# A change to a kernel

A Trainium2 kernel in Tile. Each change is traced through the code before it is run; then its result is given, and at the end why.

## The inputs

From the reference program:

~~~python
D_MODEL = 1024
BATCH = 1
SEQ = 1024
DEPTH = 1
DEC_BATCH = 8
DEC_SEQ = 8
PAST_LEN = 8192
PAGE_SIZE = 128
EPS = 1e-6
POOL_WINDOWS = (2, 4, 8, 16)
N_POOL_GROUPS = len(POOL_WINDOWS)
D_POOL = D_MODEL // 2
POOL_GROUP = D_POOL // N_POOL_GROUPS
POOL_BUF = max(POOL_WINDOWS) - 1
SSM_EXPAND = 2
D_INNER = SSM_EXPAND * D_MODEL
HEAD_DIM = 64
N_HEADS = D_INNER // HEAD_DIM
N_BC_GROUPS = 4
HEADS_PER_GROUP = N_HEADS // N_BC_GROUPS
D_STATE = 128
CONV_W = 4
D_XBC = D_INNER + 2 * N_BC_GROUPS * D_STATE
CHUNK = 128
N_BRANCH = 2
SPLITS = (D_POOL, 2 * D_POOL, 2 * D_POOL + D_INNER, 2 * D_POOL + D_INNER + D_XBC,
          2 * D_POOL + D_INNER + D_XBC + N_HEADS)
IN_COLS = 2 * D_POOL + D_INNER + D_XBC + N_HEADS + N_BRANCH * D_MODEL
kernel_name = "pool_ssd_gated_hybrid_step"
_drawn_inputs = setup_inputs
def setup_inputs(seed: int = 0) -> dict:
    key = jax.random.key(seed)
    ks = jax.random.split(key, 24)
    nrm = lambda k, shape, s: jax.random.normal(k, shape, jnp.float32) * s
    dt0 = jnp.exp(jax.random.uniform(ks[13], (DEPTH, N_HEADS), jnp.float32, np.log(1e-3), np.log(1e-1)))
    return {
        "x_prompt": nrm(ks[0], (BATCH, SEQ, D_MODEL), 1.0),
        "x_sample": nrm(ks[1], (DEC_BATCH, DEC_SEQ, D_MODEL), 1.0),
        "state_pool": nrm(ks[2], (DEPTH, DEC_BATCH, POOL_BUF, D_POOL), 1.0),
        "state_conv": nrm(ks[3], (DEPTH, DEC_BATCH, CONV_W - 1, D_XBC), 1.0),
        "state_ssm": nrm(ks[4], (DEPTH, DEC_BATCH, N_HEADS, HEAD_DIM, D_STATE), 0.5),
        "c_prompt": nrm(ks[5], (BATCH, D_MODEL), 1.0),
        "c_sample": nrm(ks[6], (DEC_BATCH, D_MODEL), 1.0),
        "w_ada": nrm(ks[7], (DEPTH, D_MODEL, 3 * D_MODEL), 0.5 * D_MODEL ** -0.5),
        "b_ada": nrm(ks[8], (DEPTH, 3 * D_MODEL), 0.02),
        "norm_g": 1.0 + nrm(ks[9], (DEPTH, D_MODEL), 0.05),
        "w_in": nrm(ks[10], (DEPTH, D_MODEL, IN_COLS), D_MODEL ** -0.5),
        "conv_w": nrm(ks[11], (DEPTH, CONV_W, D_XBC), CONV_W ** -0.5),
        "conv_b": nrm(ks[12], (DEPTH, D_XBC), 0.02),
        "dt_bias": dt0 + jnp.log(-jnp.expm1(-dt0)),
        "a_log": jnp.log(jax.random.uniform(ks[14], (DEPTH, N_HEADS), jnp.float32, 1.0, 16.0)),
        "d_skip": 1.0 + nrm(ks[15], (DEPTH, N_HEADS), 0.1),
        "ssm_norm_g": 1.0 + nrm(ks[16], (DEPTH, D_INNER), 0.05),
        "pool_w": nrm(ks[17], (DEPTH, N_POOL_GROUPS, POOL_GROUP, POOL_GROUP), POOL_GROUP ** -0.5),
        "pool_scale": 1.0 + nrm(ks[18], (DEPTH, D_POOL), 0.1),
        "w_pool_out": nrm(ks[19], (DEPTH, D_POOL, D_MODEL), D_POOL ** -0.5),
        "w_ssm_out": nrm(ks[20], (DEPTH, D_INNER, D_MODEL), D_INNER ** -0.5),
        "w_o": nrm(ks[21], (DEPTH, D_MODEL, D_MODEL), D_MODEL ** -0.5),
        "final_g": 1.0 + nrm(ks[22], (D_MODEL,), 0.05),
    }
def setup_inputs(seed=0):
    import zlib
    import numpy as np
    out = dict(_drawn_inputs(seed))
    spreads = {}
    factors = {'d_skip': 8.0, 'ssm_norm_g': 7.011, 'pool_scale': 5.987}
    for name, (base, spread) in spreads.items():
        noise = np.random.default_rng([zlib.crc32(name.encode()), seed]).standard_normal(out[name].shape)
        drawn = base * np.exp(spread * noise) if base else spread * noise
        out[name] = __import__('jax').numpy.asarray(drawn.astype(out[name].dtype))
    for name, factor in factors.items():
        out[name] = (out[name] * factor).astype(out[name].dtype)
    return out
~~~

## The kernel

This version passes the check below. Parts that the changes do not touch are left out, as marked.

~~~python
from contextlib import ExitStack
import concourse.bass as bass
import concourse.tile as tile
from concourse import mybir
from concourse.masks import make_identity
from concourse._compat import with_exitstack
F32 = mybir.dt.float32
F32R = mybir.dt.float32r
AF = mybir.ActivationFunctionType
ALU = mybir.AluOpType
PSUM = bass.MemoryType.PSUM
DRAM = bass.MemoryType.DRAM
PRI = 0
PRIO = 2000
PW = (1,)
RAW = 3
TCKW = dict(schedule_with_timeline_sim=True)
P = 128
D = 1024
KT = D // P
SEQ = 1024
NB = 8
NS = 64
T = SEQ + NS
DI = 2048
NH = 32
NG = 4
DP = 512
DX = 3072
CH = 128
NC = SEQ // CH
EPS = 1e-6
C_UP, C_ZP, C_Z, C_X, C_DT, C_G = 0, 512, 1024, 3072, 6144, 6176
XG = (2, 5, 9)
BLK = tuple((a * 128, min(b * 128, 1088) - a * 128) for a, b in zip((0,) + XG, XG))
# ... lines 36 to 42 stand in the diff
    x_prompt, x_sample, state_pool, state_conv, state_ssm, c, vecs, late, w_ada, b_ada, w_gate, w_in, w_dt,
    a_log, pool_w, w_pool_out, w_ssm_out, w_o, final_g,
    y_prompt, y_sample, new_pool_p, new_conv, new_ssm_p, new_pool_s, new_ssm_s,
):
    nc = tc.nc
    uid = [0]
    def nm(s):
        uid[0] += 1
        return f"{s}_{uid[0]}"
    cp = ctx.enter_context(tc.tile_pool(name="cp", bufs=1))
    wp = ctx.enter_context(tc.tile_pool(name="wp", bufs=3))
    sm = ctx.enter_context(tc.tile_pool(name="sm", bufs=2))
    dr = ctx.enter_context(tc.tile_pool(name="dr", bufs=1, space=DRAM))
    psA = ctx.enter_context(tc.tile_pool(name="psA", bufs=3, space=PSUM))
    psB = ctx.enter_context(tc.tile_pool(name="psB", bufs=4, space=PSUM))
    psC = ctx.enter_context(tc.tile_pool(name="psC", bufs=1, space=PSUM))
    kept = []
    def open_(name, bufs, side="left"):
        cm = tc.tile_pool(name=name, bufs=bufs, side=side, reuse_waits="tile")
        kept.append(cm)
        return cm.__enter__()
    def close(n=1):
        for _ in range(n):
            kept.pop().__exit__(None, None, None)
    hp = open_("hp", 8)
    hs = open_("hs", 3)
    pa = open_("pa", 1)
    right = tc.tile_pool(name="tf", bufs=1, side="right", reuse_waits="tile")
    tfp = right.__enter__()
    def G(shape=(P, T), dt=F32):
        return hp.tile(list(shape), dt, tag="G", name=nm("G"), bufs=8)
    def R(shape=(P, T), dt=F32):
        return hs.tile(list(shape), dt, tag="R", name=nm("R"), bufs=3)
    def Y4(pool, dt=F32R):
        return pool.tile([P, 4, T], dt, tag="Y", name=nm("Y"), bufs=2)
    def PB():
        return psB.tile([P, 512], F32, tag="ps", name=nm("ps"))
    def PA():
        return psA.tile([P, 512], F32, tag="mm", name=nm("mm"))
    def PC():
        return psC.tile([P, 512], F32, tag="pc", name=nm("pc"))
    def const(shape, name, dt=F32):
        return cp.tile(shape, dt, tag=name, name=name)
    load = nc.sync.dma_start
    store_ = nc.scalar.dma_start
    mm = nc.tensor.matmul
    act = nc.scalar.activation
    V = nc.vector
    ones = const([P, P], "ones")
    nc.gpsimd.memset(ones, 1.0)
    ident = const([P, P], "ident")
    make_identity(nc, ident)
    blk = const([NS, NB], "blk")
    nc.gpsimd.memset(blk, 1.0)
    nc.gpsimd.affine_select(blk, blk, [[-8, NB]], ALU.is_ge, 0.0, base=0, channel_multiplier=1)
    nc.gpsimd.affine_select(blk, blk, [[8, NB]], ALU.is_ge, 0.0, base=7, channel_multiplier=-1)
    eps = const([P, 1], "eps")
    nc.gpsimd.memset(eps, EPS)
    rc = const([P, 15], "rc")
    for t in range(15):
        nc.gpsimd.memset(rc[:, t:t + 1], 1.0 / (t + 1))
    c9 = R([P, KT, NB + 1])
    store_(c9, c)
    act(rc[:, 0:1], eps, AF.Silu)
    nc.gpsimd.memset(rc[:, 0:1], 1.0)
    xs_ = R([P, D])
    scT = const([P, KT, 32], "scT")
    nc.gpsimd.memset(scT, 0.0)
    vT = const([P, 44], "vT")
    pscl = vT[:, 40:44]
    def w_tile(dt=F32R):
        return wp.tile([P, 2, 4, P], dt, tag="w", name=nm("w"), bufs=4)
    def wtiles():
        t = w_tile()
        return t[:, 0], t[:, 1]
    def split(raw, kept=None, ncols=P, eng=None):
        hi, lo = wtiles()
        ins = act(hi[:, :, :ncols], raw[:, :, :ncols], AF.Copy)
        if kept is not None:
            kept.append(ins.ins)
        (eng or nc.gpsimd).tensor_tensor(lo[:, :, :ncols], raw[:, :, :ncols], hi[:, :, :ncols].bitcast(F32), ALU.subtract)
# ... lines 124 to 194 left out
    acs_d, acS_d, E_d, dts_d = dram("acs_d", [NC, NH, P]), dram("acS_d", [NB, NH, 8]), dram("E_d", [NH, NS]), dram("dts_d", [P, T])
# ... lines 196 to 200 left out
    xbc_d = [dram(f"xbc{g}", [NC, P, 6, P]) for g in range(NG)]
# ... lines 202 to 211 left out
    def splits():
# ... lines 213 to 222 left out
        def halve(n):
            (hi, raw), gain = (raws[n][:, t] for t in range(2)), jobs[n][1]
            hi = hi.bitcast(F32R)
            with tc.issue_after(paced()):
                if gain is not None:
                    for k in range(4):
                        act(raw[:, k], raw[:, k], AF.Copy, scale=vT[:, gain + k:gain + k + 1])
                act(hi, raw, AF.Copy)
            nc.gpsimd.tensor_tensor(raw.bitcast(F32R), raw, hi.bitcast(F32), ALU.subtract)
# ... lines 232 to 260 left out
    def pair_w(c0, c1, pri, second, apart=False):
        def run():
# ... lines 263 to 273 left out
            def diff(dst, x, y, op=ALU.subtract, eng=V):
                with tc.high_priority(pri):
                    eng.tensor_tensor(dst, x, y, op)
            def steps():
                t3, t2 = raw_(), raw_()
                diff(t3, b22, b12)
                yield
                diff(t2, t3, b11, ALU.add)
                if second:
                    t4 = raw_()
                    add(b21)
                    add(t2)
                    add(t3)
                    diff(t4, t2, b21, eng=nc.gpsimd)
# ... lines 288 to 294 left out
                add(t2)
# ... lines 296 to 300 left out
                diff(t2, t2, b21, eng=nc.gpsimd)
                add(t2)
                add(b22)
                yield
            def apart_():
                t3, t2 = raw_(), raw_()
                fine["n1"] = lambda: add(b21)
                fine["nt3"] = lambda: diff(t3, b22, b12)
                fine["nt2"] = lambda: diff(t2, t3, b11, ALU.add)
                fine["n2"] = lambda: add(t2)
                fine["nd"] = lambda: diff(b12, b12, b11)
                def rest():
                    t4 = raw_()
                    add(t3)
                    diff(t4, t2, b21, eng=nc.gpsimd)
# ... lines 316 to 335 left out
    def strassen(w, d0, d1, second=False):
# ... lines 337 to 366 left out
        product(w[4], a_part(1, 1), out(d0, HF, u3, u3, ALU.subtract))
# ... lines 368 to 419 left out
    CW_ = SEQ + 3 + 11 * NB
# ... lines 421 to 426 left out
    def u_unit(gi):
# ... lines 428 to 434 left out
        up = GA([P, CW_])
        us = small([P, NB, 23], "us", 1)
        def done(o, n, comb, buf):
            e = min(o + n, SEQ) - o
            comb(up[:, 15 + o:15 + o + e], 0, e)
# ... lines 440 to 442 left out
        V.memset(up[:, 0:15], 0.0)
# ... lines 444 to 448 left out
        act(u15[:, 0:15], up[:, SEQ:SEQ + 15], AF.Copy)
        store_(new_pool_p[gi], u15[:, 0:15])
        yield
        a, av = up, us
# ... lines 453 to 465 left out
        V.scalar_tensor_tensor(d[:, :SEQ], a[:, 15:15 + SEQ], 1.0 / wn, up[:, 15:15 + SEQ], ALU.mult, ALU.subtract)
        e = sm.tile([P, 15], F32, tag="edge", name=nm("edge"), bufs=1)
        nc.gpsimd.tensor_tensor(e[:, :wn - 1], a[:, 15:15 + wn - 1], rc[:, :wn - 1], ALU.mult)
        nc.gpsimd.tensor_tensor(d[:, :wn - 1], e[:, :wn - 1], up[:, 15:15 + wn - 1], ALU.subtract)
        yield 1
        V.scalar_tensor_tensor(d[:, SEQ:].rearrange("p (b t) -> p b t", t=8), av[:, :, 15:], 1.0 / wn,
                               us[:, :, 15:], ALU.mult, ALU.subtract)
        yield 1
        y = up[:, :T]
        for o, n in BLK:
            ps = PB()
            mm(ps[:, :n], pwt, d[:, o:o + n], start=True, stop=True)
            act(y[:, o:o + n], ps[:, :n], AF.Copy, scale=pscl[:, gi:gi + 1])
# ... lines 479 to 498 left out
    ORDER1 = """
# ... lines 500 to 505 left out
        h0.0 h0.1 lo1.0.V turn2.6 ada1.0 ada1.2 t0.0.A l0.0.V t0.1.A ta2.0.A pr0.0 h1.0 t2.0 l0.1.V
        t1.0.A h2.0 warm1 pr0.1 out2.3 t2.1 out2.6 l1.0.V ada1.4 ada1.6 mr1 h1.1 ta2.1.V t1.1.A
        l2.0.V pr1.0 l1.1.V h2.1 end1 pr2.0 md1 pr1.1 ta2.3.V l2.1.V pr2.1 ada2.0 h0.3 h1.2
        ada2.2 h0.2 t0.3.V t2.3 ada2.4 h2.3 t0.2.A t1.2.V l1.2.V l2.3.V ada2.6 h1.3 hi1.1 pr1.2
        l0.2.V l0.3.V t1.3.V mr2 end2 ta2.2.A lo1.1.V t2.2 pr0.2 md2 hi0.1 ta2.4.A t2.4 h0.5
        l1.3.V pr0.3 lo0.1.V pr1.3 ada3.0 h1.4 t0.5.V ada3.2 h2.2 h1.5 h2.4 t1.4.V ada3.4 l2.2.V
        h0.4 ada3.6 pr2.2 mr3 dwd t0.4.A l0.5.G t1.5.A end3 pr2.3 l0.4.V wh0 md3 h0.7
        ta2.5.A t2.5 l1.4.V h1.7 h2.5 h0.6 l2.4.V h1.6 l1.5.V pr2.4 wl0.V pr0.4 tc.V t0.7.V
        l2.5.V sgt ca1.V ca0.V cb0.V pr0.5 s1h1 m0.0 pr1.4 u0.0 t0.6.A cc0.V ta2.7.A pr1.5
        tb.V wh1 wl1.V l0.6.V t1.7.A t1.6.A l0.7.V m0.1 l1.6.V u0.1 ce0.V wh4 pr0.6 l1.7.V
        s1h0 pr0.7 pr1.6 s4h0 cb1.V wl4.V t2.6 t2.7 cc1.V m1.0 s1l0.V ta2.6.A pr1.7 sg0.1
# ... lines 517 to 525 left out
    def first():
# ... lines 527 to 539 left out
        def minus(dst, x, y, e, op=ALU.subtract):
# ... lines 541 to 552 left out
        def root(g):
            a, b = tiles[g][0], tiles[g][-1] + 1
            act(rs[:, a:b], ss[:, a:b], AF.Sqrt, bias=eps, scale=1.0 / D)
        def unit(g, e):
# ... lines 557 to 560 left out
            for i in tiles[g]:
# ... lines 562 to 565 left out
                else:
                    act(d, ident[:, :n], AF.Copy, scale=rs[:, i:i + 1])
# ... lines 568 to 621 left out
        def md_(p):
            a, b = PARTS[p]
            pv = give(("end", p))[:, :P].rearrange("p (j b) -> p j b", j=4)
            for s in (1, 0):
                m = slice(8 * s + a, 8 * s + b)
                V.tensor_tensor(md[:, m], pv[:, 2 * s:2 * s + 2, 0:9],
                                vT[:, m].unsqueeze(2).to_broadcast([P, 2, 9]), ALU.add)
                if s:
                    V.tensor_tensor(md[:, m], md[:, m],
                                    vT[:, 16 + a:16 + b].unsqueeze(2).to_broadcast([P, 2, 9]), ALU.mult)
# ... lines 632 to 634 left out
        def h(b, k):
# ... lines 636 to 638 left out
            if b < 2:
                act(hh_[k][:, o:o + w], tf[k][:, o:o + w], AF.Identity, scale=md[:, 8 + k, 0:1], bias=md[:, k, 0:1])
            else:
                act(hh_[k][:, o:o + w], tf[k][:, o:o + w], AF.Copy)
        def scaled(b, k, eg):
# ... lines 644 to 646 left out
            if eg == "A":
                act(t, t, AF.Identity, scale=sc, bias=sh)
            else:
                V.tensor_scalar(t, t, sc, sh, ALU.mult, ALU.add)
        def t_(b, k, eg="V"):
# ... lines 652 to 655 left out
            V.tensor_tensor(ts_, ts_, md[:, 8 + k, 1:9].unsqueeze(2).to_broadcast([P, NB, 8]), ALU.mult)
            V.tensor_tensor(ts_, ts_, md[:, k, 1:9].unsqueeze(2).to_broadcast([P, NB, 8]), ALU.add)
# ... lines 658 to 707 left out
        def dUo(s):
            c = HF + s * SB
            act(tf[4][:, c:c + SB], give(("dt", "U", s))[:, :SB], AF.Identity, bias=dtb[:, 0:1])
# ... lines 711 to 762 left out
        def bw(n):
            return {"b11": lambda: cols[0][:, 0:4], "b21": lambda: cols[0][:, 4:8], "b12": lambda: cols[1][:, 0:4],
                    "b22": lambda: cols[1][:, 4:8], "t2": lambda: diffs["t2"], "t3": lambda: diffs["t3"]}[n]()
# ... lines 766 to 768 left out
        def t2(e):
            diffs["t2"] = raw_()
            minus(bw("t2"), bw("t3"), bw("b11"), e, ALU.add)
        def d21(e):
            minus(bw("b21"), bw("t2"), bw("b21"), e)
        def d12(e):
            minus(bw("b12"), bw("b12"), bw("b11"), e)
        WS = ("b11", "b21", "b21", "t2", "t3", "b12", "b22")
# ... lines 777 to 795 left out
        def u(i, s):
# ... lines 797 to 805 left out
            elif i == 5:
                V.tensor_tensor(sums["c2"][:, s], sums["s1"][:, s], p, ALU.add)
                V.tensor_tensor(sums["u2"][:, s], sums["u2"][:, s], p, ALU.add)
                V.tensor_tensor(sums["u3"][:, s], sums["s1"][:, s], sums["u3"][:, s], ALU.subtract)
# ... lines 810 to 858 left out
        calls.update(tb=t2, tc=t3)
# ... lines 860 to 877 left out
    def conv_unit(mc, g, row):
# ... lines 879 to 898 left out
        act(d[:, :n], rp[:, 0:n], AF.Identity, scale=cvT[:, mc:mc + 1], bias=cvT[:, 96 + mc:97 + mc])
# ... lines 900 to 913 left out
    def dt_end():
        nc.gpsimd.memset(mask, 1.0)
        nc.gpsimd.affine_select(mask, mask, [[1, P]], ALU.is_ge, 0.0, base=0, channel_multiplier=-1)
        nc.gpsimd.memset(maskS, 1.0)
        nc.gpsimd.affine_select(maskS, maskS, [[8, NB], [1, 8]], ALU.is_ge, 0.0, base=0, channel_multiplier=-1)
        nc.gpsimd.affine_select(maskS, maskS, [[-8, NB], [0, 8]], ALU.is_ge, 0.0, base=0, channel_multiplier=1)
        nc.gpsimd.tensor_copy(blkS.rearrange("p (b i) -> p b i", i=8), blk.unsqueeze(2).to_broadcast([NS, NB, 8]))
# ... lines 921 to 928 left out
        def tmp(tag, bufs):
            return sp.tile([P, 512], F32, tag=tag, name=nm(tag), bufs=bufs)[:, :F]
        yield
        yield
        yield
        x = tmp("xd", 2)
        for c0 in (0, 4, 8):
            ps = PB()
            if c0 == 8:
                V.memset(ps[NS:, :P], 0.0)
            cs = range(c0, min(c0 + 4, 9))
            for c in cs:
                n = P if c < 8 else NS
                nc.tensor.transpose(ps[:n, (c - c0) * P:(c - c0 + 1) * P], s0[:, c // 4, c % 4 * P:c % 4 * P + P] if c < 8 else s1, ident)
            V.tensor_reduce(x[:, c0 * NH:(c0 + len(cs)) * NH].rearrange("p (c h) -> p c h", h=NH),
                            ps[:, :len(cs) * P].rearrange("p (c r h) -> p c h r", r=4, h=NH),
                            axis=mybir.AxisListType.X, op=ALU.add)
        yield
        r, e, p = tmp("xd", 2), tmp("xw", 1), tmp("hT", 1)
        qs = sp.tile([P, 2, 512], F32, tag="h0", name="qs", bufs=H0B)
        q, s2 = qs[:, 0, :F], qs[:, 1, :F]
        V.tensor_scalar(r, x, 0.0, None, ALU.max)
        act(e, x, AF.Abs)
        act(e, e, AF.Exp, scale=-1.0)
        act(A, A, AF.Exp)
        yield
        V.tensor_scalar(q, e, 2.0, None, ALU.add)
        V.reciprocal(q, q)
        V.tensor_tensor(e, e, q, ALU.mult)
        V.tensor_tensor(s2, e, e, ALU.mult)
        V.tensor_scalar(p, s2, 1.0 / 17, None, ALU.mult)
        yield
        for kk in (15, 13, 11, 9, 7, 5, 3):
            V.scalar_tensor_tensor(p, p, 1.0 / kk, s2, ALU.add, ALU.mult)
            if kk in (11, 5):
                yield
        V.scalar_tensor_tensor(p, p, 1.0, e, ALU.add, ALU.mult)
        dt = dtT.rearrange("p c h -> p (c h)")
        V.scalar_tensor_tensor(dt, p, 2.0, r, ALU.mult, ALU.add)
        a = q
        V.tensor_tensor(a.rearrange("p (c h) -> p c h", h=NH), dtT,
                        A.unsqueeze(1).to_broadcast([P, 9, NH]), ALU.mult)
        yield
        yield
        yield
        yield
        am = e[:NS, :256].rearrange("p (b h) -> p b h", h=NH)
        V.tensor_tensor(am, a[:NS, 256:F].unsqueeze(1).to_broadcast([NS, NB, NH]),
                        blk.unsqueeze(2).to_broadcast([NS, NB, NH]), ALU.mult)
        pa_ = PB()
        mm(pa_[:, :256], mask, a[:, :256], start=True, stop=True)
        mm(pa_[:NS, 256:F], maskS.rearrange("p b i -> p (b i)"), a[:NS, 256:F], start=True, stop=True)
        pt = PB()
        mm(pt[:, :256], ones, a[:, :256], start=True, stop=True)
        mm(pt[:NS, 256:F], blkS, a[:NS, 256:F], start=True, stop=True)
        pe = PB()
        mm(pe[:, :256], ones[:NS], e[:NS, :256], start=True, stop=True)
        ac = acT.rearrange("p c h -> p (c h)")
        wd = wdT.rearrange("p c h -> p (c h)")
        for n, f in ((P, slice(0, 256)), (NS, slice(256, F))):
            V.tensor_copy(ac[:n, f], pa_[:n, f])
            V.tensor_tensor(wd[:n, f], pt[:n, f], ac[:n, f], ALU.subtract)
            act(wd[:n, f], wd[:n, f], AF.Exp, scale=-1.0)
            V.tensor_tensor(wd[:n, f], wd[:n, f], dt[:n, f], ALU.mult)
        act(Elb.rearrange("p c h -> p (c h)"), pt[:, :256], AF.Exp, scale=-1.0)
        act(ElS.rearrange("p b h -> p (b h)"), pe[:, :256], AF.Exp, scale=-1.0)
        yield
        yield
        for c0 in (8, 0, 4):
            cs = range(c0, min(c0 + 4, 9))
            n = sum(P if c < 8 else NS for c in cs)
            ps = PB()
            for c in cs:
                m = P if c < 8 else NS
                nc.tensor.transpose(ps[:NH, (c - c0) * P:(c - c0) * P + m], acT[:m, c, :], ident[:m, :m])
            if c0 == NC:
                Es[0] = sp.tile([P, 2, 512], F32, tag="h0", name="E", bufs=H0B)[:NH, 0, :NS]
                V.tensor_copy(Es[0], ps[:NH, :n])
                store_(acS_d.rearrange("b h t -> h b t"), Es[0].rearrange("h (b t) -> h b t", t=8))
            else:
                at = sp.tile([P, 512], F32, tag="xd", name=nm("at"), bufs=2)[:NH]
                V.tensor_copy(at[:, :n], ps[:NH, :n])
                store_(acs_d[c0:c0 + 4].rearrange("c h t -> h c t"), at.rearrange("h (c t) -> h c t", t=P))
    Es = [None, None]
    def samples_load():
        Es[1] = spt([NS, NH, 8], "dS", 1)
        load(Es[1], acS_d.unsqueeze(1).to_broadcast([NB, 8, NH, 8]))
    def samples_decay():
        dS = Es[1]
        V.tensor_tensor(dS, dS, acT[:NS, NC, :].unsqueeze(2).to_broadcast([NS, NH, 8]), ALU.subtract)
        V.tensor_scalar(dS, dS, 0.0, None, ALU.max)
        act(dS, dS, AF.Exp, scale=-1.0)
        act(Es[0], Es[0], AF.Exp, scale=-1.0)
        store_(E_d, Es[0])
# ... lines 1023 to 1030 stand in the diff
    def load_E(E2, g):
        for hh in range(2):
            load(E2[64 * hh:64 * hh + 64],
                 E_d[8 * g:8 * g + 8].rearrange("(q h) t -> h q t", h=2)[hh].partition_broadcast(64))
    def inner(xd, dec, S, state=None, cE=None):
        pi = PB()
        for q in range(4):
            o = [pi[64 * hh:64 * hh + 64, q * S:(q + 1) * S] for hh in range(2)]
            for hh in range(2):
                mm(o[hh], xd[:S, 2 * q + hh, :], dec[:S, 2 * q + hh], start=True, stop=state is None)
            for hh in range(2 if state is not None else 0):
                h = 2 * q + hh
                mm(o[hh], state[:, h * 64:h * 64 + 64], cE[:, h], start=False, stop=True)
        return pi[:, :4 * S].rearrange("p (q i) -> p q i", i=S)
    def spt(shape, tag, bufs, dt=F32):
        return sp.tile(list(shape), dt, tag=tag, name=nm(tag), bufs=bufs)
    class Samples:
        def __init__(self, g):
            self.g, self.h0, self.half = g, {}, {}
        def load_h0(self, i):
            self.h0[i] = h0 = spt([P, 2, 512], "h0", H0B)
            for a in range(2):
                load(h0[:, a], state_ssm[self.g, 2 * i + a])
        def begin(self):
            g = self.g
            self.xb = xb = spt([P, 6, NS], "hst", 2)
            load(xb, xbs_d[g])
        def rows(self):
            g, S, xb = self.g, NS, self.xb
            heads = slice(8 * g, 8 * g + 8)
            px = PB()
            for q in range(4):
                nc.tensor.transpose(px[:S, q * P:(q + 1) * P], xb[:, q], ident)
            self.pc = pc = PB()
            pb = pc[:S, P:2 * P]
            nc.tensor.transpose(pb, xb[:, 4], ident)
            mm(pc[:S, :S], xb[:, 4], xb[:, 5], start=True, stop=True)
            pv = px[:S].rearrange("p (h d) -> p h d", d=64)
            parts = spt([P, 2, 5 * P], "xw", 1)[:S]
            hi, lo = parts[:, 0], parts[:, 1]
            V.tensor_tensor(lo[:, :512].rearrange("p (h d) -> p h d", d=64), pv,
                            wdT[:S, NC, heads].unsqueeze(2).to_broadcast([S, 8, 64]), ALU.mult)
            self.xd = xd = spt([P, 8, 64], "xd", 2)
            V.tensor_tensor(xd[:S], pv, dtT[:S, NC, heads].unsqueeze(2).to_broadcast([S, 8, 64]), ALU.mult)
            act(hi[:, :512].bitcast(F32R), lo[:, :512], AF.Copy)
            act(hi[:, 512:].bitcast(F32R), pb, AF.Copy)
            V.tensor_tensor(lo[:, :512].bitcast(F32R), lo[:, :512], hi[:, :512], ALU.subtract)
            V.tensor_tensor(lo[:, 512:].bitcast(F32R), pb, hi[:, 512:], ALU.subtract)
            for c in range(2):
                for a in range(2):
                    to = xr_d[g][:, c, a]
                    if a == c:
                        nc.gpsimd.dma_start(to, parts[:, a])
                    else:
                        nc.gpsimd.dma_start(to[..., :512], hi[:, :512] if a == 0 else lo[:, :512])
                        nc.gpsimd.dma_start(to[..., 512:], hi[:, 512:] if c == 0 else lo[:, 512:])
        def weigh(self):
            g, S, xb = self.g, NS, self.xb
            self.dec = dec = spt([P, 640], "dec", 3)[:S, :512].rearrange("p (h t) -> p h t", t=S)
            pc = self.pc
            cb = pc[:S, S:2 * S]
            V.tensor_tensor(cb, pc[:S, :S], maskS.rearrange("p b i -> p (b i)"), ALU.mult)
            V.tensor_tensor(dec.rearrange("p h (b i) -> p h b i", i=8),
                            Es[1][:, 8 * g:8 * g + 8].unsqueeze(2).to_broadcast([S, 8, NB, 8]),
                            cb.rearrange("p (b i) -> p b i", i=8).unsqueeze(1).to_broadcast([S, 8, NB, 8]), ALU.mult)
        def spread(self, hf):
            cz = spt([P, 4, 32], "cz", 2)
            V.memset(cz, 0.0)
            V.tensor_copy(cz[:, :, 8 * hf:8 * hf + 8], self.xb[:, 5, 32 * hf:32 * hf + 32].rearrange("p (b i) -> p b i", i=8))
            self.half[hf] = [cz]
        def split(self, hf):
            both = spt([P, 640], "dec", 3, F32R)
            load(both.bitcast(F32), xr_d[self.g][4 * hf:4 * hf + 4].rearrange("b c a i f -> (b c a i) f"))
            self.half[hf] += [both[:, :512], both[:, 512:]]
        def within(self):
            g, xb = self.g, self.xb
            self.E2 = spt([P, 4, NS], "E2", 1)
            load_E(self.E2, g)
            self.t = t = spt([P, 4, P], "xd", 2)[:, :, :NS]
            for q in range(4):
                act(t[:, q], xb[:, q], AF.Copy, scale=Dv[:, 4 * g + q:4 * g + q + 1])
            V.tensor_tensor(t, inner(self.xd, self.dec, NS), t, ALU.add)
        def state(self, hf):
# ... lines 1114 to 1118 left out
        def decay(self, hf):
            g = self.g
            for i in range(2):
                j = 4 * hf + 2 * i
                hv = self.h0[2 * hf + i].rearrange("p a (h d) -> p a h d", d=64)
                nc.gpsimd.tensor_tensor(hv, hv, ElS[:, j:j + 2, 8 * g:8 * g + 8].unsqueeze(3).to_broadcast([P, 2, 8, 64]), ALU.mult)
# ... lines 1125 to 1185 left out
            yield
            m.state(1)
            m.out()
            m.update(0)
            m.decay(1)
            if n:
                n.load_h0(0)
            yield
            if n:
                n.rows()
                n.spread(0)
                n.weigh()
                n.load_h0(1)
            else:
                m.update(1)
            yield
        gs_[-1].end()
        yield
    def cc(m):
        return C_X + m * P
    def xpair(g, i):
        m = 4 * g + 2 * i
        return pair(cc(m), cc(m + 1), conv_unit(m, g, 2 * i), conv_unit(m + 1, g, 2 * i + 1))
    def bcpair(g):
        return pair(cc(16 + g), cc(20 + g), conv_unit(16 + g, g, 4), conv_unit(20 + g, g, 5))
    def upair(gi):
        return pair(C_UP + gi * P, C_ZP + gi * P, u_unit(gi), zp_unit(gi), second=False)
    def gpair(c0, func, d, second=False, put=store_):
        return pair(c0, c0 + P, to_dram(func, d[0], put), to_dram(func, d[1], put), PRI, second, second)
    zpairs = [gpair(C_Z + m * P, AF.Silu, (z_d[m // 4][:, m % 4], z_d[m // 4][:, m % 4 + 1]), m == 2) for m in range(0, 16, 2)]
    gpairs = [gpair(C_G + m * P, AF.Sigmoid, gp_d[m:m + 2]) for m in range(0, 8, 2)]
    gpairs += [gpair(C_G + D + m * P, AF.Sigmoid, gs_d[m:m + 2], put=nc.gpsimd.dma_start if m == 6 else store_) for m in range(2, 8, 2)]
    light = zpairs + gpairs
    heavy = [upair(3)]
    for g in range(NG):
        heavy += [xpair(g, 0), xpair(g, 1), bcpair(g)]
        if g < 3:
            heavy.append(upair(2 - g))
    LAST = 10
    hst = [None] * NG
    PH = 3
    CKL = ("sz", "v")
    def ckt(shape, tag, bufs=2, dt=F32):
        return (cl if tag in CKL else ca if tag in ("dec", "xb", "cE", "bc") else ck).tile(list(shape), dt, tag=tag, name=nm(tag), bufs=bufs)
    def finish(g, o, S, v, sz, y=None):
        V.tensor_tensor(v, v if y is None else y, sz, ALU.mult)
        yhc = yh[g][:, :, o:o + S]
        act(yhc, v, AF.Copy)
        act(sz, v, AF.Square)
        nc.gpsimd.tensor_tensor(yl[g][:, :, o:o + S], v, yhc.bitcast(F32), ALU.subtract)
        nc.gpsimd.tensor_tensor(sz[:, 0:2], sz[:, 0:2], sz[:, 2:4], ALU.add)
        sa = sq_acc[:, o:o + S]
        if g == 0:
            nc.gpsimd.tensor_tensor(sa, sz[:, 0], sz[:, 1], ALU.add)
        else:
            nc.gpsimd.tensor_tensor(sz[:, 0], sz[:, 0], sz[:, 1], ALU.add)
            nc.gpsimd.tensor_tensor(sa, sa, sz[:, 0], ALU.add)
    def sample_end(g):
        sz = ckt([P, 4, NS], "szs", 1)
        load(sz, z_d[g][:, :, SEQ:])
        v = ckt([P, 4, NS], "v", 1)
        load(v, ys_d[g])
        yield
        finish(g, SEQ, NS, v, sz)
    szs = []
    def load_sz(j):
        g, c = divmod(j, NC)
        szs.append(ckt([P, 4, P], "sz", 3))
        load(szs[-1], z_d[g][:, :, c * P:c * P + P])
    def chunk(g, c):
        o = c * P
        dec = ckt([P, 8, P], "dec", 3)
        decays(dec, g, c)
        bc = ckt([P, 2, P], "bc", 3)
        load(bc, xbc_d[g][c][:, 4:6])
        Bf, Cf = bc[:, 0], bc[:, 1]
        xb = ckt([P, 4, P], "xb", 5)
        load(xb, xbc_d[g][c][:, 0:4])
        yield
        if c > 0:
# ... lines 1266 to 1272 stand in the diff
        for q in range(4):
            nc.tensor.transpose(px[:, q * P:(q + 1) * P], xb[:, q], ident)
        pbc = PB()
        nc.tensor.transpose(pbc[:, :P], Bf, ident)
        mm(pbc[:, P:2 * P], Bf, Cf, start=True, stop=True)
        bt = ckt([P, 2, P], "bt", 2, F32R)
        act(bt[:, 0], pbc[:, :P], AF.Copy)
        pxv = px.rearrange("p (h d) -> p h d", d=64)
        heads = slice(8 * g, 8 * g + 8)
        xw, xh, xl = ckt([P, 512], "xw", 1), ckt([P, 512], "xh", 2, F32R), ckt([P, 512], "xl", 2, F32R)
        V.tensor_tensor(xw.rearrange("p (h d) -> p h d", d=64), pxv,
                        wdT[:, c, heads].unsqueeze(2).to_broadcast([P, 8, 64]), ALU.mult)
        if c > 0:
            act(pbc[:, 2 * P:3 * P], Cf, AF.Copy)
        act(xh, xw, AF.Copy)
        nc.gpsimd.tensor_tensor(xl, xw, xh.bitcast(F32), ALU.subtract)
        xd = ckt([P, 8, 64], "xd", 2)
# ... lines 1290 to 1299 stand in the diff
        if c == 0:
            yh[g], yl[g] = [Y4(hs if g % 2 else hp) for _ in range(2)]
        pu = PC()
        mm(pu, bt[:, 0], xh, start=True, stop=False)
        mm(pu, bt[:, 1], xh, start=False, stop=False)
        mm(pu, bt[:, 0], xl, start=False, stop=True)
        pi = inner(xd, dec, P, *((hst[g], cE) if c > 0 else ()))
        hn = ckt([P, 512], "hst", 2)
        if c == 0:
            act(hn, pu, AF.Copy)
        else:
            nc.gpsimd.tensor_tensor(hn.rearrange("p (h d) -> p h d", d=64), hst[g].rearrange("p (h d) -> p h d", d=64),
                                    Elb[:, c, heads].unsqueeze(2).to_broadcast([P, 8, 64]), ALU.mult)
            V.tensor_tensor(hn, hn, pu, ALU.add)
        hst[g] = hn
        for q in range(4):
            V.scalar_tensor_tensor(pi[:, q], xb[:, q], Dv[:, 4 * g + q:4 * g + q + 1], pi[:, q], ALU.mult, ALU.add)
        yield
        finish(g, o, P, xb, szs.pop(0), pi)
        if c == NC - 1:
            store_(new_ssm_p[g], hn)
    def p_split():
        ph, pl = Y4(hs), Y4(hs)
        ph_.extend(ph[:, gi] for gi in range(4))
        pl_.extend(pl[:, gi] for gi in range(4))
        for gi in range(4):
            load(pl[:, gi].bitcast(F32), yp_d[:, gi])
        yield
        for gi in range(4):
            act(ph[:, gi], pl[:, gi].bitcast(F32), AF.Copy)
        yield
        for gi in (0, 2, 1, 3):
            y = pl[:, gi].bitcast(F32)
            (nc.gpsimd if gi % 2 == 0 else V).tensor_tensor(pl[:, gi], y, ph[:, gi].bitcast(F32), ALU.subtract)
            if gi % 2:
                yield
    ph_, pl_ = [], []
    p_in = p_split()
    def run_units(units, ahead=1, beside=None):
        pend = {}
        widx = [i for i, u in enumerate(units) if u[0] is not None]
        nxt = 0
        done_w = 0
        for i, (pf, run) in enumerate(units):
            if pf is not None:
                while nxt < len(widx) and nxt <= done_w + ahead:
                    pend[widx[nxt]] = units[widx[nxt]][0]()
                    nxt += 1
                done_w += 1
                it = run(pend.pop(i))
                for _ in it or ():
                    if beside is not None:
                        beside()
            else:
                run(None)
        while later:
            step()
    def plain(f):
        return (None, lambda w: f())
    def weave(main, side):
        out, j = [], 0
        for i, u in enumerate(main):
            out.append(u)
            e = (i + 1) * len(side) // len(main)
            out += side[j:e]
            j = e
        return out
    def to_conv():
        nonlocal right
        right.__exit__(None, None, None)
        right = tc.tile_pool(name="ga", bufs=1, side="right", reuse_waits="tile")
        gas.append(right.__enter__())
    def to_ssd():
        nonlocal right, sd, sp, mask, maskS, blkS, dtT, acT, wdT, Elb, ElS
        right.__exit__(None, None, None)
        sd_cm = tc.tile_pool(name="sd", bufs=1, side="right", reuse_waits="tile")
        sd = sd_cm.__enter__()
        right_all.append(sd_cm)
        def one(shape, name):
            return sd.tile(shape, F32, tag=name, name=name, bufs=1)
        mask, maskS, blkS = one([P, P], "mask"), one([NS, NB, 8], "maskS"), one([NS, NS], "blkS")
        dtT, acT, wdT = one([P, 9, NH], "dtT"), one([P, 9, NH], "acT"), one([P, 9, NH], "wdT")
        Elb, ElS = one([P, NC, NH], "Elb"), one([P, NB, NH], "ElS")
# ... lines 1383 to 1388 left out
    sd = sp = mask = maskS = blkS = dtT = acT = wdT = Elb = ElS = None
# ... lines 1390 to 1434 left out
    def to_chunks():
# ... lines 1436 to 1440 left out
        seq.extend(chunk(g, c) for g in range(NG) for c in range(NC))
# ... lines 1442 to 1445 left out
    run_units(light[-LAST:], 1, samples_beside)
    for _ in side:
        pass
    in_line((mybir.EngineType.PE,))
    if not seq:
        to_chunks()
    for _ in p_in:
        pass
    close(1)
    cl = open_("cl", 2)
    right = tc.tile_pool(name="ck", bufs=2, side="right", reuse_waits="tile")
    ck = right.__enter__()
    for shape, tag, bufs in (((P, 8, 64), "xd", 2), ((P, 2, P), "bt", 2), ((P, 2, 512), "ph", PH), ((P, 4, NS), "szs", 1), ((P, 512), "t2", 1),
                             ((P, 512), "hst", 2), ((P, 512), "xw", 1), ((P, 512), "xh", 2), ((P, 512), "xl", 2)):
        ckt(shape, tag, bufs)
    sq_acc = hs.tile([P, T], F32, tag="sq", name="sq_acc", bufs=1)
    def P_unit(m):
        def run(w):
            sg = first_g.pop(0)
            if m < 7:
                first_g.append(R())
                load(first_g[0], gp_d[m + 1])
            def done(o, n, ps):
                V.tensor_tensor(sg[:, o:o + n], ps[:, :n], sg[:, o:o + n], ALU.mult)
            yield from gemm_(w, ph_, pl_, 4, done)
            store_(m1_d[m], sg)
        return (ready(wp_d[m]), run)
    def S_unit(g, m, done):
        def run(w):
            rh = [yh[g][:, q] for q in range(4)]
            rl = [yl[g][:, q] for q in range(4)]
            yield from gemm_(w, rh, rl, 4, done(m))
        return (ready(ws_d[g][m]), run)
    def s_done(m):
        if acc[m] is None:
            acc[m] = G()
            def done(o, n, ps, a=acc[m]):
                act(a[:, o:o + n], ps[:, :n], AF.Copy)
        else:
            def done(o, n, ps, a=acc[m]):
                V.tensor_tensor(a[:, o:o + n], ps[:, :n], a[:, o:o + n], ALU.add)
        return done
    prods = []
    for m in range(8):
        prods.append(P_unit(m))
    for g in range(NG - 1):
        prods += [S_unit(g, m, s_done) for m in range(8)]
    made = 0
    left = iter(())
    def pieces():
        ws = first_ws
        nxt = len(ws)
        for i, (pf, run) in enumerate(prods):
            while nxt < len(prods) and nxt <= i + 2:
                ws[nxt] = prods[nxt][0]()
                nxt += 1
            yield from run(ws.pop(i))
    pc_ = pieces()
    wo_d = [dram(f"wo{k}", [P, 2, 4, 512]) for k in range(5)]
    oB11, oT3, oT2, oT1, oT4 = range(5)
    def wo_splits():
        outs = []
        def part(o, k, t):
            both = ck.tile([P, 2, 512], F32R, tag="ph", name=nm("ph"), bufs=PH)
            act(both[:, 0], t, AF.Copy)
            nc.gpsimd.tensor_tensor(both[:, 1], t, both[:, 0].bitcast(F32), ALU.subtract)
            outs.append((wo_d[o][:, :, k], both.bitcast(F32)))
        def out():
            while outs:
                load(*outs.pop(0))
        left_, right_ = slice(0, 512), slice(512, 1024)
        def row(o):
            t = R()
            load(t[:, :D], w_o[0, o:o + P, :])
            return t
        up, dn = row(0), None
        yield
        for k in range(4):
            out()
            if k:
# ... lines 1526 to 1543 stand in the diff
            out()
            part(oT2, k, t2)
            if k < 3:
                up = row(k * P + P)
            yield
        out()
        part(oT3, 3, dn[:, right_])
        yield
        out()
        part(oT4, 3, dn[:, left_])
        yield
        out()
    wos = wo_splits()
    RATE = 2.56
    FRONT = 4
    BEFORE = 4
    def products(t):
        nonlocal made
        while made < RATE * t:
            next(pc_, None)
            made += 1
    ORDER = ("PE","SP")
    first_engines = (mybir.EngineType.PE, mybir.EngineType.Activation, mybir.EngineType.DVE, mybir.EngineType.SP)
    in_line(first_engines, True)
    next(seq[0])
    for _ in range(FRONT - 1):
        next(pc_)
    next(seq[0])
    load_sz(0)
    next(seq[1])
    next(pc_)
    in_line(first_engines)
    order = tuple(mybir.EngineType[e] for e in ORDER)
    for i in range(len(seq)):
        if i + 1 < len(seq):
            next(seq[i + 1])
        products(i + 0.4)
        if i > 0:
            next(seq[i - 1], None)
        next(seq[i], None)
        if i % NC == 1:
            ends = sample_end(i // NC)
            next(ends)
        if i + 3 < len(seq):
            next(seq[i + 3])
        if i + 1 < len(seq):
            load_sz(i + 1)
        if i + 2 < len(seq):
            next(seq[i + 2])
        next(seq[i], None)
        if i % NC == 4:
            next(ends, None)
        if i > 7:
            next(wos, None)
        products(i + 1.0)
    next(seq[-1], None)
    for _ in wos:
        pass
    for _ in range(BEFORE):
        next(pc_)
    right.__exit__(None, None, None)
    while right_all:
        right_all.pop().__exit__(None, None, None)
    close(1)
    mp = ctx.enter_context(tc.tile_pool(name="mp", bufs=1, side="right", reuse_waits="tile"))
    def M(shape=(P, T), dt=F32):
        return mp.tile(list(shape), dt, tag="m", name=nm("m"), bufs=2)
    def part4(name):
        return mp.tile([P, 4, 512], F32R, tag=name, name=name, bufs=1)
    sq_h = mp.tile([P, T], F32R, tag="sq_h", name="sq_h", bufs=1)
    sq_l = M(dt=F32R)
    ones_r = sm.tile([P, P], F32R, tag="stc", name=nm("ones_r"), bufs=4)
    act(ones_r, ones, AF.Copy)
    rstd = mp.tile([P, T], F32, tag="rstd", name="rstd", bufs=1)
    for o, n in GB:
        s = slice(o, o + n)
        act(sq_h[:, s], sq_acc[:, s], AF.Copy)
        V.tensor_tensor(sq_l[:, s], sq_acc[:, s], sq_h[:, s].bitcast(F32), ALU.subtract)
    for o, n in GB:
        ps = PB()
        mm(ps[:, :n], ones_r, sq_h[:, o:o + n], start=True, stop=False)
        mm(ps[:, :n], ones_r, sq_l[:, o:o + n], start=False, stop=True)
        act(rstd[:, o:o + n], ps[:, :n], AF.Ln, bias=eps, scale=1.0 / DI)
        next(pc_, None)
    act(rstd, rstd, AF.Exp, scale=-0.5)
# ... lines 1629 to 1647 left out
    def cut(src_, hi, lo, eng=nc.gpsimd):
        act(hi, src_.bitcast(F32), AF.Copy)
        eng.tensor_tensor(lo, src_.bitcast(F32), hi.bitcast(F32), ALU.subtract)
    yb11 = b_load(oB11, Y4(hp))
    yt3 = b_load(oT3, Y4(hp))
    def parts(m):
        a, k = acc[m], m % 4
        if m < 4:
            cut(a[:, lo_], a11h[:, k], a11l[:, k])
            c = s3[:, k % 2 * 512:k % 2 * 512 + 512]
            V.tensor_tensor(c, a[:, lo_], a[:, up_], ALU.subtract)
            cut(c, s3h[:, k], s3l[:, k])
        else:
            b = acc[k]
            V.tensor_tensor(b[:, up_], b[:, up_], a[:, up_], ALU.add)
            V.tensor_tensor(b[:, lo_], b[:, up_], b[:, lo_], ALU.subtract)
# ... lines 1664 to 1707 left out
    for k in range(4):
        nc.gpsimd.tensor_tensor(s2l[:, k], acc[k][:, lo_], s2h[:, k].bitcast(F32), ALU.subtract)
    for k in range(4):
        nc.gpsimd.tensor_tensor(s1l[:, k], acc[k][:, up_], s1h[:, k].bitcast(F32), ALU.subtract)
# ... lines 1712 to 1715 left out
    for j, t in enumerate(wtiles()):
        for k in range(4):
            a = acc[4 * j + k][:, SEQ:]
            act(t[:, k, 0:NS], a, AF.Copy)
            V.tensor_tensor(t[:, k, NS:P], a, t[:, k, 0:NS].bitcast(F32), ALU.subtract)
# ... lines 1721 to 1757 left out
    px, py, pz = PA(), PA(), PA()
# ... lines 1759 to 1768 left out
    for k in range(4):
        cut(acc[4 + k][:, lo_], a12h[:, k], a12l[:, k], V)
        V.tensor_tensor(acc[4 + k][:, lo_], acc[4 + k][:, lo_], acc[k][:, lo_], ALU.subtract)
# ... lines 1772 to 1831 left out
    def sample_rows():
# ... lines 1833 to 1845 left out
        act(sso[:, 8:9], ps[:, 0:1], AF.Sqrt, bias=eps, scale=1.0 / D)
# ... lines 1847 to 1852 left out
    def end_row(i, half, c0, cw, ps, sign):
# ... lines 1854 to 1868 left out
        act(rl, sq, AF.Sqrt, bias=s3_[:, i:i + 1], scale=1.0 / D)
        V.reciprocal(rl, rl)
        def scale():
            act(other[:, :384] if last else other, other[:, :384] if last else other, AF.Copy, scale=rl)
# ... lines 1873 to 1879 left out
        if i == 6:
            held.append(scale)
        else:
            scale()
# ... lines 1884 to 1890 left out
    def fourth_(i, c0, cw, ps):
        end_row(4 + i, 0, c0, cw, ps, ALU.subtract)
# ... lines 1893 to 1948 left out
~~~

## The check

Each version is built for the chip and then run in the instruction-level simulator with its race detector on. The run must end, and the outputs must be finite and agree with the reference within bounds. A version can fail by a data race, a semaphore race, a deadlock, NaN or inf, wrong values, a read of memory that it has not written, or a refusal by the build. The simulator fills memory that was never written with NaN and refuses most reads of bytes that still belong to an earlier tile. Tile gives a tile its slot at its first write; tiles of one tag take their slots in the order in which the code first writes them, while other ready work may be reordered; a deadlock over slots is found when the kernel is built.

## Change 1, to the kernel above

~~~diff
--- before.py
+++ after.py
@@ -36,7 +36,7 @@
 GB = ((0, 384), (384, 352), (736, 352))
 WINS = (2, 4, 8, 16)
 HF, SB = T // 2, T // 4
-FAR = 1e30
+TOP = 4.0
 @with_exitstack
 def tile_pool_ssd_step(
     ctx: ExitStack, tc: tile.TileContext,
@@ -1023,8 +1023,6 @@
     SSTEPS = 7
     def decays(dec, g, c):
         load(dec, acs_d[c, 8 * g:8 * g + 8, :].partition_broadcast(P))
-    def far(dec, c):
-        nc.gpsimd.affine_select(dec, dec, [[0, 8], [1, P]], ALU.is_ge, FAR, base=0, channel_multiplier=-1)
     def exps(dec, g, c):
         for h in range(8):
             act(dec[:, h], dec[:, h], AF.Exp, bias=acT[:, c, 8 * g + h:8 * g + h + 1], scale=-1.0)
@@ -1266,7 +1264,6 @@
             cE = ckt([P, 8, P], "cE")
             act(cE, dec, AF.Exp, scale=-1.0)
         if g > 0 or c > 0:
-            far(dec, c)
             exps(dec, g, c)
             yield
         px = PB()
@@ -1290,10 +1287,10 @@
         V.tensor_tensor(xd, pxv, dtT[:, c, heads].unsqueeze(2).to_broadcast([P, 8, 64]), ALU.mult)
         if g == c == 0:
             yield
-            far(dec, c)
             exps(dec, g, c)
         V.tensor_tensor(bt[:, 1], pbc[:, :P], bt[:, 0].bitcast(F32), ALU.subtract)
-        V.tensor_tensor(dec, dec, pbc[:, P:2 * P].unsqueeze(1).to_broadcast([P, 8, P]), ALU.mult)
+        V.tensor_tensor(pbc[:, P:2 * P], pbc[:, P:2 * P], mask, ALU.mult)
+        V.scalar_tensor_tensor(dec, dec, TOP, pbc[:, P:2 * P].unsqueeze(1).to_broadcast([P, 8, P]), ALU.min, ALU.mult)
         if c > 0:
             V.tensor_tensor(cE, cE, pbc[:, 2 * P:3 * P].unsqueeze(1).to_broadcast([P, 8, P]), ALU.mult)
         yield
@@ -1526,18 +1523,18 @@
                 part(oT3, k - 1, dn[:, right_])
             old, dn = dn, row(512 + k * P)
             yield
-            V.tensor_tensor(dn[:, right_], dn[:, right_], up[:, right_], ALU.subtract)
-            V.tensor_tensor(up[:, right_], up[:, right_], up[:, left_], ALU.subtract)
+            nc.gpsimd.tensor_tensor(dn[:, right_], dn[:, right_], up[:, right_], ALU.subtract)
+            nc.gpsimd.tensor_tensor(up[:, right_], up[:, right_], up[:, left_], ALU.subtract)
             out()
             if k:
                 part(oT4, k - 1, old[:, left_])
             yield
             t2 = ckt([P, 512], "t2", 1)
-            V.tensor_tensor(t2, dn[:, right_], up[:, left_], ALU.add)
+            nc.gpsimd.tensor_tensor(t2, dn[:, right_], up[:, left_], ALU.add)
             out()
             part(oT1, k, up[:, right_])
             yield
-            V.tensor_tensor(dn[:, left_], t2, dn[:, left_], ALU.subtract)
+            nc.gpsimd.tensor_tensor(dn[:, left_], t2, dn[:, left_], ALU.subtract)
             out()
             part(oB11, k, up[:, left_])
             yield
~~~

### Trace

1. The hunks.
- `FAR = 1e30` becomes `TOP = 4.0`.
- `far` is removed. It was a GpSimd `affine_select` on the SBUF tile `dec` [128, 8, 128], tag "dec", bufs 3.
- The call `far(dec, c)` before `exps` is removed for `g > 0 or c > 0`.
- The call is also removed for `g == c == 0`. A new VectorE product writes `pbc[:, P:2 * P]` (psB, tag "ps") in place with `mask`. The product on `dec` becomes a `scalar_tensor_tensor` with `TOP`, `ALU.min`, `ALU.mult`.
- Four `tensor_tensor` in `wo_splits` move from VectorE to GpSimd, on `up`, `dn` (tag "R") and `t2` (tag "t2").

2. What `dec` holds. `decays` loads `acs_d[c, 8g:8g+8, :]` to all partitions, so `dec[p, h, t] = acs[h, t]`. `acs_d` is the transpose of `acT`. `acT` comes from `mm(pa_[:, :256], mask, a[:, :256])`. `mask[p, t]` is 1 where t − p ≥ 0, so `acT[t]` is the sum of `a[p]` for p ≤ t. `a = dtT * A` with `act(A, A, AF.Exp)`, and both factors are positive, so `acs` rises with t. `exps` computes exp(−acs[t] + acT[p]). Before the change `far` set entries with t < p to 1e30, which gave exp(−1e30) = 0. Now those entries are exp of a positive sum of up to 127 terms.

3. Can that exponent overflow fp32? The limit is about 88.7. `A` is drawn from 1 to 16, and `dt0` log-uniformly from 1e-3 to 0.1. A head with A = 10 and dt0 = 0.05 gives 0.5 per step, or 63.5 at p = 127, t = 0. `dt` is the softplus of a projection of roughly unit spread plus `dt_bias`. For small values the softplus is near exp, so the mean rises by about e^0.5 ≈ 1.6, to about 100. The condition is A·dt0·1.6·127 > 88.7, or A·dt0 > 0.44.
- A = 16 needs dt0 > 0.027, a share of ln(0.1/0.027)/ln(100) = 0.28.
- A = 12 gives 0.22, A = 8 gives 0.13, and A below 4.4 gives 0.
- The mean over A is about 0.13 per head. For 32 heads, 0.87^32 ≈ 0.01.

So at least one head almost surely overflows, and `exps` writes +inf (or a saturated value) into `dec` for t well below p.

4. Does the overflow spread? The new line computes min(dec, 4.0) × in1. For p = 127, t = 0, min(inf, 4.0) = 4.0, times a masked value of 0, gives 0. No inf × 0 arises, because the min comes first. For t ≥ p the exponent is at most 0 up to rounding, so dec ≤ about 1 and `TOP` never clips it. At t = p, `mask` is 1 and the old `is_ge` also kept the entry. Between `exps` and this line nothing else reads `dec`. `act(cE, dec, AF.Exp, scale=-1.0)` comes before `exps` and read `dec` before `far` in the old code, so `cE` is unchanged. `inner` reads `dec` only after the min. The outputs therefore match the old ones. The inf lives in `dec` from `exps` to the min. The check as stated asks for finite outputs. It does not state whether an inf in an intermediate tile fails a run, and the Trainium skill does not say.

5. Orientation of the mask. `mm(pbc[:, P:2 * P], Bf, Cf)` gives out[p, t] = B_p · C_t. Here p is the source step on partitions and t is the target step on the free axis. `mask` uses pattern `[[1, P]]` with `channel_multiplier=-1`, the same t − p ≥ 0 test as `far` with `[[0, 8], [1, P]]`. The zeros fall on the same entries for c = 0, c = 4 and c = 7, since neither mask depends on c.

6. Is `mask` written and alive? `dt_end` writes it by `memset` and `affine_select`. `chunk` depends on `acs_d`, which `dt_end` stores later from a product that reads `mask`. The tile comes from `sd`, whose manager goes into `right_all`. That list is emptied by `while right_all: right_all.pop().__exit__` only after the chunk loop and `next(seq[-1], None)`. `dtT`, `wdT`, `acT` and `Elb` share the pool and are read in `chunk` as well. `mask` has its own tag with bufs 1 and only one tile, so no other tile waits for its slot. The longer life creates neither a stale read nor a slot cycle.

7. Operand legality. The PSUM page of the Trainium skill allows VectorE at most one tensor input from PSUM and only 4-byte writes there. The mask product has one PSUM input, one SBUF input and an fp32 output. The `scalar_tensor_tensor` has `dec` in SBUF, an immediate, and one broadcast PSUM input. Its patterns are [128, 8, 128], two free dimensions. All operands start at partition 0. Both lines meet those rules.

8. The bank of `pbc`. Accesses in code order:
- PE writes columns 0–127 and 128–255.
- ScalarE reads 0–127 and, for c > 0, writes 256–383.
- VectorE reads 0–127, now writes 128–255, reads them, then reads 256–383.

The new write shares the bank with both ScalarE accesses. Tile serialises same-bank pairs of two engines within one tile, and it draws the read-after-write edge from the mask product to the `dec` product. No matmul writes `pbc` after the VectorE write, so the written-bits play no part. The tile's last reader is still the `cE` or `dec` product.

9. Waits lost with `far`. It waited on the DMA into `dec` and on the `cE` read, and `exps` waited on it. Now `exps` reads the DMA's bytes directly and gets that edge from the access history. It overwrites `dec` after the `cE` activation on the same engine, a write-after-read that Tile tracks.

10. The GpSimd moves. `up`, `dn` and `t2` are fp32 SBUF tiles, so GpSimd touches no PSUM. Each read and write stays on the same partitions. At k = 0, `dn` right becomes dn − up before `up` right is overwritten, and Tile keeps that order as a write-after-read. `t2` reads the new `dn` right. At k = 3, `part(oT3, 3, ...)` reads it after the final write. `t2` (bufs 1) at k waits for `part(oT2, k-1)`, whose activation and GpSimd subtract were traced earlier. The "R" slots rotate as before: `old` is last read by `part(oT4, k - 1)`, which precedes the next `row`. `in_line` is not printed. `ORDER` names only PE and SP for the loop, so no forced GpSimd order appears in the printed lines.

11. Weighing. No race, illegal operand, stale read or slot cycle follows from the printed lines. The riskiest new value is the overflow in `exps`, near certain by step 3. It is closed by `V.scalar_tensor_tensor(dec, dec, TOP, ..., ALU.min, ALU.mult)` before any product or output sees it. A failure would need the simulator to stop on a non-finite intermediate, which would be E. The forecast is a pass, with that risk substantial.

Verdict before the run: it passes the check (chance of passing: 60 in 100).

### Result

The version produced NaN or inf.

~~~text
NonfiniteError: dt.float32@dec_1369_9913_set+896:[[1024, 128], [1, 128]]_acted has 2193 nonfinite elements, 13.385009765625%
~~~

## Trying a fix

Step 3 found it: `exps` overflows where t < p. The message's `_acted` is that activation's output; offset 896 = 7 × 128 is `dec[:, 7]`, where 2193 of 128 × 128 = 16384 entries are nonfinite, 13.385 %. The later `ALU.min` is too late; the exponent needs the bound.

~~~diff
--- before.py
+++ after.py
@@ -1025,4 +1025,5 @@
         load(dec, acs_d[c, 8 * g:8 * g + 8, :].partition_broadcast(P))
     def exps(dec, g, c):
+        V.tensor_tensor(dec, dec, acT[:, c, 8 * g:8 * g + 8].unsqueeze(2).to_broadcast([P, 8, P]), ALU.max)
         for h in range(8):
             act(dec[:, h], dec[:, h], AF.Exp, bias=acT[:, c, 8 * g + h:8 * g + h + 1], scale=-1.0)
~~~

The maximum with `acT` makes every exponent at most 0, so `exps` writes at most 1. Entries with t ≥ p keep their values up to rounding; the rest become 1 and `mask` zeroes them. The line stands after the `cE` read and serves both calls. It adds one VectorE pass over SBUF operands per chunk and no tile. What remains at risk is the forced order of the first chunk and a second fault in the GpSimd moves; both look small. Chance of passing: 87 in 100.

The patched version passed the check.

The run confirms that bounding the exponent before `act(..., AF.Exp, ...)` cures the fault (the patched version was not run on a chip). The `mask` product and the GpSimd moves stay. The patch takes back part of the change: `far` is gone, but a VectorE pass over `dec` replaces it, and `TOP` now clips nothing. Subtracting `acT` and clamping at 0 before an Exp without the bias, as `samples_decay` does, would bound the exponent too.

## Why change 1 failed

The deciding rule comes from the message: the simulator stops on a nonfinite activation result even in an intermediate tile, before a later `ALU.min` can bound it. Before the change, `far` protected these lines by writing `FAR = 1e30` where t < p, so the Exp there gave 0. By arithmetic min(inf, 4.0) × 0 = 0, so outputs would stay finite; how the chip's Exp and min treat this overflow was not run.

The trace in hindsight. Step 3 found the overflow and judged it near certain. Step 4 then left its effect open: "It does not state whether an inf in an intermediate tile fails a run". Step 11 called it "closed by `V.scalar_tensor_tensor(dec, dec, TOP, ..., ALU.min, ALU.mult)`". The forecast of a pass thus rested on only outputs being tested for finiteness. The printed list of failures has "NaN or inf" without limiting it to outputs, so the overflow, which step 11 already named as the riskiest value, should have made a failure by NaN or inf the forecast. The kernel before the change also pointed that way: `far` guarded this Exp, and `samples_decay` clamps with `V.tensor_scalar(dS, dS, 0.0, None, ALU.max)` before its Exp. The deciding step 3 holds, and so does step 5 on the mask's orientation: the mask product stands in the patched version, which passes.

To carry over. When a change moves a causal mask or clamp from before an Exp to after it, bound the exponent on the masked entries with the input ranges. If the inputs drive it past about 88.7, the Exp gives inf and this simulator stops at the activation, whatever a later min would repair.
